# A change to a kernel

A Trainium2 kernel in raw Bass. Each change is traced through the code before it is run; then its result is given, and at the end why.

## The inputs

From the reference program:

~~~python
D_MODEL = 1024
BATCH = 1
SEQ = 512
DEPTH = 1
N_META = 16
D_CONV_GRP = D_MODEL
CONV_WIDTH = 3
CONV_HEADS = 8
SSD_HEADS = 16
SSD_HEAD_DIM = 64
D_SSD = SSD_HEADS * SSD_HEAD_DIM
SSD_GROUPS = 4
D_STATE = 128
SSD_CONV = 4
CHUNK = 128
D_MIX = D_CONV_GRP + D_SSD
SSD_XBC = D_SSD + 2 * SSD_GROUPS * D_STATE
D_IN_PROJ = 3 * D_CONV_GRP + D_SSD + SSD_XBC + SSD_HEADS
N_EXPERTS = 32
TOP_K = 4
D_FF = D_MODEL
SWIGLU_ALPHA = 1.702
SWIGLU_LIMIT = 7.0
MOE_BLOCK = 128
EPS = 1e-5
kernel_name = "hymba_conv_ssd_moe_layer"
_drawn_inputs = setup_inputs
def setup_inputs(seed: int = 0) -> dict:
    key = jax.random.key(seed)
    ks = jax.random.split(key, 24)
    f32 = jnp.float32
    nrm = lambda k, shp, s: jax.random.normal(k, shp, f32) * s
    dt = jnp.exp(jax.random.uniform(ks[9], (DEPTH, SSD_HEADS), f32)
                 * (jnp.log(0.1) - jnp.log(0.001)) + jnp.log(0.001))
    return {
        "x": nrm(ks[0], (BATCH, SEQ, D_MODEL), 1.0),
        "meta_tokens": nrm(ks[1], (N_META, D_MODEL), 1.0),
        "norm_mix_w": 1.0 + nrm(ks[2], (DEPTH, D_MODEL), 0.02),
        "w_in": nrm(ks[3], (DEPTH, D_MODEL, D_IN_PROJ), D_MODEL ** -0.5),
        "conv_short_w": nrm(ks[4], (DEPTH, CONV_WIDTH, D_CONV_GRP), CONV_WIDTH ** -0.5),
        "conv_norm_w": 1.0 + nrm(ks[5], (DEPTH, D_CONV_GRP), 0.02),
        "ssd_conv_w": nrm(ks[6], (DEPTH, SSD_CONV, SSD_XBC), SSD_CONV ** -0.5),
        "ssd_conv_b": nrm(ks[7], (DEPTH, SSD_XBC), 0.01),
        "ssd_dt_bias": dt + jnp.log(-jnp.expm1(-dt)),
        "ssd_a_log": jnp.log(jax.random.uniform(ks[8], (DEPTH, SSD_HEADS), f32, 1.0, 16.0)),
        "ssd_d": 1.0 + nrm(ks[10], (DEPTH, SSD_HEADS), 0.1),
        "ssd_norm_w": 1.0 + nrm(ks[11], (DEPTH, D_SSD), 0.02),
        "w_out": nrm(ks[12], (DEPTH, D_MIX, D_MODEL), D_MIX ** -0.5),
        "norm_ffn_w": 1.0 + nrm(ks[13], (DEPTH, D_MODEL), 0.02),
        "router_w": nrm(ks[14], (DEPTH, D_MODEL, N_EXPERTS), D_MODEL ** -0.5),
        "router_b": nrm(ks[15], (DEPTH, N_EXPERTS), 0.01),
        "w_gate_up": nrm(ks[16], (DEPTH, N_EXPERTS, D_MODEL, 2 * D_FF), D_MODEL ** -0.5),
        "b_gate_up": nrm(ks[17], (DEPTH, N_EXPERTS, 2 * D_FF), 0.01),
        "w_down": nrm(ks[18], (DEPTH, N_EXPERTS, D_FF, D_MODEL), D_FF ** -0.5),
        "b_down": nrm(ks[19], (DEPTH, N_EXPERTS, D_MODEL), 0.01),
        "norm_final_w": 1.0 + nrm(ks[20], (D_MODEL,), 0.02),
    }
def setup_inputs(seed=0):
    import zlib
    import numpy as np
    out = dict(_drawn_inputs(seed))
    spreads = {}
    factors = {'b_gate_up': 8.0, 'b_down': 8.0, 'norm_final_w': 2.946}
    for name, (base, spread) in spreads.items():
        noise = np.random.default_rng([zlib.crc32(name.encode()), seed]).standard_normal(out[name].shape)
        drawn = base * np.exp(spread * noise) if base else spread * noise
        out[name] = __import__('jax').numpy.asarray(drawn.astype(out[name].dtype))
    for name, factor in factors.items():
        out[name] = (out[name] * factor).astype(out[name].dtype)
    return out
~~~

## The kernel

This version passes the check below. Parts that the changes do not touch are left out, as marked.

~~~python
from contextlib import ExitStack
import numpy as np
import concourse.bass as bass
from concourse import mybir
F32 = mybir.dt.float32
F32R = mybir.dt.float32r
BF16 = mybir.dt.bfloat16
I32 = mybir.dt.int32
U32 = mybir.dt.uint32
ALU = mybir.AluOpType
ACT = mybir.ActivationFunctionType
AX_X = mybir.AxisListType.X
ds = bass.ds
P = 128
D = 1024
KC = D // P
META = 16
SEQ = 512
LEN = META + SEQ
TT = SEQ // P
# ... lines 21 to 23 left out
XBC_TILES = 16
EXPERTS, TOPK = 32, 4
EPS = 1e-5
ALPHA, LIMIT = 1.702, 7.0
BLOCK = 96
# ... lines 29 to 31 left out
LIST = 2 * EXPERTS
PAD = 4096
GU, DN = 8, 4
TURNS = "GGGGDDGGDDGGDDDD"
PIECE = KC * 256
PIECES = GU + DN
LANES, LANE = 4, 32
GRANULES = BLOCK // LANE
QUARTER = D // LANES
FF_LANE = D // LANES
FF_BLOCKS = FF_LANE // LANE
# ... lines 43 to 56 left out
        self.eng, self.sem, self.before, self.n = eng, sem, 0, 0
    def done(self, ins):
        ins.then_inc(self.sem, 1)
        self.n += 1
# ... lines 61 to 64 left out
        self.before, self.n = i * per + self.start, 0
    def leave(self, times):
        assert self.n == self.per, (self.n, self.per)
        self.before, self.n = self.start + self.per * times, 0
def build(nc, xT_d, xrow_d, par_d, wdt_d, win_d, wout_d, rows_d, rw_d, rb_d, moe_d, bgu_d, bd_d, out_d):
    ctx = ExitStack()
    with ctx:
# ... lines 72 to 86 left out
        late_a = sb("reg_a", [P, XBC_TILES * LEN])
# ... lines 88 to 92 left out
        moe_f = sb("moe_f", [P, (2 + 2 * KC) * SEQ])
# ... lines 94 to 107 left out
        def slot(s):
            return ring[:, s * PIECE:(s + 1) * PIECE] if s < SLOTS else ring2[:, (s - SLOTS) * PIECE:(s - SLOTS + 1) * PIECE]
        def two_slots(h):
            s = 2 * h
            return ring[:, s * PIECE:(s + 2) * PIECE] if s < SLOTS else ring2[:, (s - SLOTS) * PIECE:(s - SLOTS + 2) * PIECE]
# ... lines 113 to 115 left out
        def view(region, at, *shape):
            n = int(np.prod(shape))
            v = region[:, at:at + n]
            if len(shape) == 2:
                v = v.rearrange("p (a b) -> p a b", a=shape[0])
            if len(shape) == 3:
                v = v.rearrange("p (a b c) -> p a b c", a=shape[0], b=shape[1])
            return v
# ... lines 124 to 159 left out
        lane_sums = view(late_a, 7840, P)
        stack = view(late_a, 8288, EXPERTS)
        slot_iota1 = view(late_a, 8320, BLOCK)
        own = view(late_a, 8416, TT, 2)
        chosen1 = view(late_a, 6848, TT, BLOCK)
        x_first = view(late_a, 5824, D)
# ... lines 166 to 177 left out
        x0T = view(moe_f, 8448, KC, BLOCK)
        def turned_out(hf):
            return x_first[0:BLOCK, :].rearrange("p (b l r) -> p l b r", b=KC, l=LANES)[:, 2 * hf:2 * hf + 2]
        posb = view(late_a, 4608, TT, EXPERTS)
        picked = view(late_a, 4736, TOPK, EXPERTS)
        logit = view(late_a, 4864, EXPERTS)
        flag = view(late_a, 4928, EXPERTS, BLOCKS_MAX - 1)
        cum = view(late_a, 5120, EXPERTS * (BLOCKS_MAX - 1))
        hit = view(late_a, 5312, EXPERTS * (BLOCKS_MAX - 1))
        hit2 = view(late_a, 5504, EXPERTS * (BLOCKS_MAX - 1))
        gm = view(late_a, 5696, TT, EXPERTS)
        xg = view(moe_f, 5120, GRANULES, QUARTER)
        y_sb = view(moe_f, 1024, GRANULES, QUARTER)
        xT = view(moe_f, 1792, KC, BLOCK)
        glu, up, sig = (view(moe_f, 2560 + n * FF_BLOCKS * BLOCK, FF_BLOCKS, BLOCK) for n in range(3))
# ... lines 193 to 208 stand in the diff
        dtk = sb("dtk", [P, 3 * (P + LANE)])
        eps_col = sb("eps_col", [P, 1])
        dec = sb("dec", [P, HEADS])
        ident = sb("ident", [P, P])
        ones = sb("ones", [P, P])
        mask = sb("mask", [P, P])
        lt_bf = sb("lt_bf", [P, P], BF16)
        ones_bf = sb("ones_bf", [P, P], BF16)
# ... lines 217 to 228 left out
        gates = sb("gates", [P, TT * TOPK])
        small = sb("small", [P, 8])
        cnt = sb("cnt", [P, EXPERTS])
        pos_f = sb("pos_f", [P, TT * TOPK])
        pos_i = sb("pos_i", [P, TT * TOPK], U32)
        val = sb("val", [P, TT * TOPK * 2], I32)
        more_f = sb("more_f", [P, 4])
        more_i = sb("more_i", [P, 4], I32)
        blocks = sb("blocks", [P, 2 * LIST + 6], I32)
# ... lines 238 to 243 stand in the diff
        xT_in = [sem(f"xT_in{n}") for n in range(4)]
        par_in, rows_in, router_in = sem("par_in"), sem("rows_in"), sem("router_in")
        w_in = [sem(f"w_in{s}") for s in range(PIECES)]
        extra_in = [sem("extra_in0"), sem("extra_in1"), sem("extra_in2")]
        consts = sem("consts")
        table_filled, acs_out, acs_in = sem("table_filled"), sem("acs_out"), sem("acs_in")
        eps_ready, warm_ready, sqa_ready, sqv_ready = (
# ... lines 251 to 283 left out
        idx_in, idx_moved, x_in, xT_ready, lane_ready = (
            sem("idx_in"), sem("idx_moved"), sem("x_in"), sem("xT_ready"), sem("lane_ready"))
        bias_in, bias_ready = sem("bias_in"), sem("bias_ready")
        gu_used, dn_used, gu_free, glu_ready, sig_ready, act_ready = (
            sem("gu_used"), sem("dn_used"), sem("gu_free"), sem("glu_ready"), sem("sig_ready"), sem("act_ready"))
        gate_raw, up_ready, lin_ready = sem("gate_raw"), sem("up_ready"), sem("lin_ready")
        y_ready, y_out, y_room = sem("y_ready"), sem("y_out"), sem("y_room")
        bd_in, gm_ready, gmT_done, gmT_ready, bias_done = (
            sem("bd_in"), sem("gm_ready"), sem("gmT_done"), sem("gmT_ready"), sem("bias_done"))
        yk_in, o_sum, o_ms, o_ready, out_out = (
            [[sem(f"yk_in{n}_{hf}") for n in range(TT)] for hf in range(2)], sem("o_sum"), sem("o_ms"), sem("o_ready"), sem("out_out"))
        diag_ready, part_done = sem("diag_ready"), sem("part_done")
# ... lines 296 to 298 left out
        A_TILES, A_ITER = 4, XBC_TILES // 4
        B_TILES, B_USES = 6, 8
        TD_B = XBC_TILES
        TD_C = TD_B + B_USES * TT
        WT_B = XBC_TILES
        WT_C = WT_B + B_TILES * TT
        FREE_C = 1 + XBC_TILES // 2 + 4 * TT
# ... lines 306 to 312 stand in the diff
        def pair(k, hf, n):
            return bank[:, 2 * (k % 2) + hf, 0:n]
        def col(name, at, n=1):
            return par[:, ds(PAR[name] + at, n)]
        def tap_conv(t, k):
            return par[:, ds(t * 4 + (PAR["ssd_conv"] + k), 1)]
        block = ctx.enter_context(nc.Block())
        @block.sync
        def _(sp):
# ... lines 322 to 325 left out
            sp.dma_start(slot(0)[:, 0:KC * 256], win_d[0]).then_inc(w_in[0], 16)
            sp.dma_start(slot(1)[:, 0:KC * 256], win_d[1]).then_inc(w_in[1], 16)
# ... lines 328 to 330 left out
            def hold(sem, value):
                sp.wait_ge(sem, value)
                sp.sem_inc(sp_passed, 1)
            with sp.Fori(1, A_ITER) as i:
                for s in range(2):
                    hold(wl_ready, i * A_TILES - 1 + s)
                    sp.dma_start(slot(s)[:, 0:KC * 256], win_d[ds(2 * i + s, 1)]).then_inc(w_in[s], 16)
            def second(i, waits):
                for s in range(3):
                    if waits:
                        hold(wl_ready, WT_B + (i * B_TILES - B_TILES) + 4 + s)
                    elif s < 2:
                        sp.wait_ge(wl_ready, WT_B - 1 + s)
                    sp.dma_start(slot(s)[:, 0:KC * 256], win_d[ds(8 + 3 * i + s, 1)]).then_inc(w_in[s], 16)
# ... lines 345 to 356 left out
            for s in range(4):
                if s < 3:
                    sp.wait_ge(wl_ready, WT_B + B_TILES * (TT - 1) + 4 + s)
                sp.dma_start(slot(s)[:, 0:KC * 256], win_d[8 + 3 * TT + s]).then_inc(w_in[s], 16)
            sp.wait_ge(y_done, TT)
            def wout(r, s):
                sp.dma_start(slot(s)[:, 0:2 * D], wout_d[r]).then_inc(w_in[s], 16)
# ... lines 364 to 378 left out
            for q in range(2):
                sp.dma_start(slot(q), one_piece(0, q)).then_inc(w_in[q], 16)
            for m in range(TT):
                if m == TT - 1:
                    for n in range(4):
                        sp.wait_ge(wout_used, 5 + n)
                        for q in (2 + n, SLOTS + n):
                            sp.dma_start(slot(q), one_piece(0, q)).then_inc(w_in[q], 16)
                    for q in range(SLOTS + 4, PIECES):
                        sp.dma_start(slot(q), one_piece(0, q)).then_inc(w_in[q], 16)
                    sp.dma_start(bias, bgu_d).then_inc(bias_in, 16)
                    sp.dma_start(y_last[BLOCK:P, :], bd_d).then_inc(bd_in, 16)
# ... lines 391 to 405 left out
            def pair_of(e, h):
                return moe_d[ds(e, 1), h].rearrange("o p w -> (o p) w")
            def gate_up_pair(j, e, h):
                hold(gu_used, j * GU + (2 * h + 2 - GU))
                sp.dma_start(two_slots(h), pair_of(e, h)).then_inc(w_in[2 * h + 1], 16)
            def down_pair(j, e, h):
                hold(dn_used, j * DN + (DN + 2 * h + 2 - GU))
                sp.dma_start(two_slots(h), pair_of(e, h)).then_inc(w_in[2 * h + 1], 16)
# ... lines 414 to 419 left out
            hold(gu_used, 4)
            sp.dma_start(slot(3), one_piece(1, 3)).then_inc(w_in[3], 16)
            for h in (2, 3):
                gate_up_pair(1, 1, h)
            for h, used in enumerate((2, GU + 4)):
                hold(gu_used, used)
                sp.dma_start(two_slots(h), pair_of(2, h)).then_inc(w_in[2 * h + 1], 16)
# ... lines 427 to 430 left out
            with sp.Fori(3, EXPERTS) as j:
                weights(j, j, j - 1)
            sp.wait_ge(list_in, 16)
            n_blocks = sp.value_load(blocks[0:1, 2 * LIST + 4:2 * LIST + 5], min_val=EXPERTS, max_val=LIST - 1)
            def expert_of(j):
                return sp.value_load(blocks[0:1, ds(2 * j + 1, 1)], min_val=0, max_val=EXPERTS - 1)
            with sp.If(n_blocks > EXPERTS):
# ... lines 438 to 449 stand in the diff
            for m in range(TT - 1):
                sp.wait_ge(o_ready, m + 1)
                sp.dma_start(out_d[m * P:(m + 1) * P, :], o_sb[m]).then_inc(out_out, 16)
            for hf in range(2):
                c = slice(hf * 512, (hf + 1) * 512)
                sp.wait_ge(o_ready, TT + hf)
                sp.dma_start(out_d[(TT - 1) * P:, c], o_sb[TT - 1][:, c]).then_inc(out_out, 16)
            sp.wait_ge(out_out, 16 * (TT + 1))
        @block.gpsimd
        def _(pool):
            steps = Steps(pool, pool_steps)
            g = nc.gpsimd
            steps.done(g.memset(ones[:, :], 1.0))
            steps.done(g.memset(ident[:, :], 0.0))
# ... lines 464 to 466 left out
            steps.done(g.memset(pad_tile, PAD * LANES))
            steps.done(g.memset(blocks[:, :], 0))
            steps.settled()
            g.affine_select(out=ident[:, :], in_=ident[:, :], compare_op=ALU.not_equal, fill=1.0, base=0,
# ... lines 471 to 475 left out
            for t, pattern, base in ((iota_e, [[1, EXPERTS]], 0), (iota_cap, [[CAPACITY, EXPERTS]], 0),
                                     (blk_base, [[CAPACITY, EXPERTS], [BLOCK, BLOCKS_MAX - 1]], BLOCK),
# ... lines 478 to 483 left out
            g.iota(v3[:, :, :, 0], pattern=[[P * LANES, TT], [0, TOPK]], base=0, channel_multiplier=LANES).then_inc(consts, 1)
            g.iota(v3[:, :, :, 1], pattern=[[P * TOPK * LANES, TT], [LANES, TOPK]], base=0, channel_multiplier=TOPK * LANES).then_inc(consts, 1)
# ... lines 486 to 491 left out
            def hold(*waits):
                for sem, value in waits:
                    pool.wait_ge(sem, value)
                pool.sem_inc(pool_passed, 1)
# ... lines 496 to 501 left out
            with pool.Fori(1, TT) as i:
                hold((state_ready, i + 1))
                g.tensor_copy(chunk, xbc[:, :, ds(i * P + META, P)]).then_inc(chunk_ready, 1)
# ... lines 505 to 511 left out
            for m in range(TT):
                pool.wait_ge(pos_ready, m + 1)
                for k in range(TOPK):
                    c = m * TOPK + k
# ... lines 516 to 520 left out
            pool.wait_ge(table_out, 16 * TT * TOPK)
            for s in n2_out:
                pool.wait_ge(s, 16 * TT // 2)
            n2_parts = n2_d.rearrange("t (l x) -> (t l) x", l=LANES)
            yk_parts = yk_d.rearrange("t (l x) -> (t l) x", l=LANES)
            def list_rows(base):
                for l in range(LANES):
                    pool.dma_start(idx_raw[l * LANE:(l + 1) * LANE, :],
                                   table_d[ds(base, BLOCK), :].rearrange("(b a g) t -> a b (g t)", a=PARTS, g=GRANULES)
                                   ).then_inc(idx_in, 16)
            def lane_rows():
                return g.tensor_tensor(idx_next[:, :], idx_raw[:, :], lane_off[:, :], ALU.add)
            def gather():
                for n in range(GRANULES):
                    g.indirect_dma_start(out=xg[:, n, :], out_offset=None, in_=n2_parts,
                                         in_offset=bass.IndirectOffsetOnAxis(
                                             ap=idx_next[:, 2 * n:2 * n + 1].bitcast(U32), axis=0),
                                         bounds_check=SEQ * LANES - 1, oob_is_err=False).then_inc(x_in, 16)
            def scatter():
                for n in range(GRANULES):
                    g.indirect_dma_start(out=yk_parts, in_=y_sb[:, n, :], in_offset=None,
                                         out_offset=bass.IndirectOffsetOnAxis(
                                             ap=idx_now[:, 2 * n + 1:2 * n + 2].bitcast(U32), axis=0),
# ... lines 544 to 550 stand in the diff
            lane_rows().then_inc(idx_moved, 1)
            pool.wait_ge(idx_moved, 1)
            gather()
            move_rows(mid2, idx_next)
            list_rows(0)
            pool.wait_ge(idx_in, 2 * 16 * LANES)
            g.tensor_tensor(idx_now[:, :], idx_raw[:, :], lane_off[:, :], ALU.add).then_inc(idx_moved, 1)
            pool.wait_ge(idx_moved, 3)
            list_rows(CAPACITY)
            pool.wait_ge(idx_in, 3 * 16 * LANES)
            g.tensor_tensor(mid1[:, :], idx_raw[:, :], lane_off[:, :], ALU.add).then_inc(idx_moved, 1)
            pool.wait_ge(idx_moved, 4)
            list_rows(3 * CAPACITY)
            pool.wait_ge(list_in, 16)
            n_blocks = pool.value_load(blocks[0:1, 2 * LIST + 4:2 * LIST + 5], min_val=EXPERTS, max_val=LIST - 1)
            pool.wait_ge(x_in, 16 * GRANULES)
            pool.wait_ge(idx_in, 4 * 16 * LANES)
            lane_rows().then_inc(idx_moved, 1)
            pool.wait_ge(idx_moved, 5)
            pool.sem_inc(y_room, 1)
            pool.wait_ge(first_done, 2)
            for q in range(GRANULES):
# ... lines 573 to 579 stand in the diff
                list_rows(base)
                hold((y_ready, j + 2))
                scatter()
                hold((idx_in, j * (16 * LANES) + 80 * LANES), (x_in, j * (16 * GRANULES) + 32 * GRANULES),
                     (y_out, j * (16 * GRANULES) + 16 * GRANULES))
                pool.sem_inc(y_room, 1)
                move_rows(idx_now, mid1)
                hold((idx_moved, j * 4 + 6))
                move_rows(mid1, mid2)
                hold((idx_moved, j * 4 + 7))
                move_rows(mid2, idx_next)
                hold((idx_moved, j * 4 + 8))
                lane_rows().then_inc(idx_moved, 1)
                hold((idx_moved, j * 4 + 9))
        @block.scalar
        def _(act):
# ... lines 596 to 605 left out
            a.activation(t1.rearrange("p (h l) -> p h l", h=2), bank[:, 0:2, 0:HALF], ACT.Sqrt, scale=1.0 / D,
                         bias=eps_col[:, 0:1]).then_inc(rs_root, 1)
            def split(n, done, s, t, here=None):
                if here is not None:
                    act.wait_ge(w_in[s], here)
                if done is not None:
                    act.wait_ge(tile_done, done)
                a.copy(w_hi[:, n % 2, :], slot(s)[:, t * KC * P:(t + 1) * KC * P]).then_inc(wh_ready, 1)
            split(0, None, 0, 0, 16)
            split(1, None, 1, 0, 16)
            for c in range(KC):
                act.wait_ge(norm_ready, c + 1)
                a.copy(n_hi[:, c, :], nT[:, c, :]).then_inc(nh_ready, 1)
# ... lines 619 to 654 left out
            a.copy(b_tok[0:META, :, :].rearrange("p g n -> p (g n)"), bank[0:META, 6, :]).then_inc(meta_b, 1)
            with act.Fori(0, TT) as i:
# ... lines 657 to 672 left out
                a.copy(b_tok.rearrange("p g n -> p (g n)"), bank[:, 6, :]).then_inc(b_ready, 1)
# ... lines 674 to 693 left out
            def out_high(r):
                act.wait_ge(w_in[WOUT_SLOT[r]], 16 * WOUT_USE[r])
# ... lines 696 to 698 left out
                a.copy(out_hi(r), slot(WOUT_SLOT[r])).then_inc(out_hi_ready, 1)
            def y_high(t):
# ... lines 701 to 707 left out
                a.copy(y_hi(t), y_tile(t)).then_inc(y_hi_ready, 1)
# ... lines 709 to 761 left out
            def route(m, turned=False):
# ... lines 763 to 766 left out
                a.copy(lane_sums, bank[:, 2 * m, 0:P]).then_inc(part_ready, 1)
                act.wait_ge(top_ready, m + 1)
                a.activation(gates[:, m * TOPK:(m + 1) * TOPK], top[:, 0:TOPK], ACT.Exp, bias=small[:, 4:5],
# ... lines 770 to 778 left out
            a.copy(turned_out(0), bank[0:BLOCK, 0, :].rearrange("p (l b r) -> p l b r", l=2, b=KC)).then_inc(first_kept[0], 1)
            act.wait_ge(first_done, 2)
            act.wait_ge(first_turned, 2)
            a.copy(turned_out(0), bank[0:BLOCK, 3, :].rearrange("p (l b r) -> p l b r", l=2, b=KC)).then_inc(first_kept[0], 1)
            act.wait_ge(gmT_done, 1)
            a.copy(last_of[BLOCK:P, :], bank[0:EXPERTS, 4, :]).then_inc(gmT_ready, 1)
            act.sem_inc(y_ready, 1)
            def sigmoid(j):
                act.wait_ge(glu_ready, j + 1)
                a.activation(sig, glu, ACT.Sigmoid, scale=ALPHA).then_inc(sig_ready, 1)
            def evict(j):
                act.wait_ge(dn_used, j * DN + 3 * DN)
                act.wait_ge(y_room, j + 1)
                y = bank[:, 3:5, :].rearrange("p a b -> p (a b)")
                a.copy(y_sb.rearrange("p g x -> p (g x)"), y[:, 0:GRANULES * QUARTER]).then_inc(y_ready, 1)
# ... lines 794 to 810 stand in the diff
        @block.vector
        def _(dve):
            steps = Steps(dve, dve_steps)
            v = nc.vector
            roots = [0]
            def rooted(base=None):
                roots[0] += 1
# ... lines 818 to 832 left out
            def split(n, count, s, t):
                dve.wait_ge(wh_ready, count)
                v.tensor_tensor(w_lo[:, n % 2, :], slot(s)[:, t * KC * P:(t + 1) * KC * P],
# ... lines 836 to 868 left out
            for lo, hi in ((0, P), (P, P + META)):
                v.tensor_tensor_scan(acs_t[:, lo:hi], ones[:, 0:hi - lo], da_t[:, lo:hi], 0.0,
                                     ALU.mult, ALU.add).then_inc(acs_ready, 1)
# ... lines 872 to 882 left out
            v.tensor_copy(dtk[0:META, 3 * P:], bank[0:META, 7, 3 * P:3 * (P + LANE)]).then_inc(dtk_ready, 1)
# ... lines 884 to 886 left out
            v.tensor_tensor(xw[0:META, :, :], bank[0:META, 4:6, :].rearrange("p a (h d) -> p (a h) d", d=HD),
                            dtk[0:META, 3 * P + LANE:3 * P + LANE + HEADS].unsqueeze(2).to_broadcast([META, HEADS, HD]), ALU.mult).then_inc(meta_x, 1)
# ... lines 889 to 904 left out
            for l in range(LANES):
                v.memset(lane_off[l * LANE:(l + 1) * LANE, :], l).then_inc(lane_ready, 1)
# ... lines 907 to 920 left out
            def chunk_step(i, third=True):
# ... lines 922 to 987 left out
                v.tensor_tensor(state.rearrange("p h d -> p (h d)"), state.rearrange("p h d -> p (h d)"),
                                bank[:, 6:8, :].rearrange("p a b -> p (a b)"), ALU.add).then_inc(state_ready, 1)
# ... lines 990 to 1068 left out
            def residual(m):
# ... lines 1070 to 1074 left out
                v.tensor_tensor(h2[:, m, :], x_res[:, m % 2, :], bank[:, 2 * m:2 * m + 2, :].rearrange("p a b -> p (a b)"),
                                ALU.add).then_inc(h2_ready, 1)
            def root_mean(m):
                dve.wait_ge(h2_ss, m + 1)
                v.tensor_scalar(small[:, m:m + 1], small[:, m:m + 1], 1.0 / D, EPS, ALU.mult, ALU.add).then_inc(rs_raw, 1)
# ... lines 1080 to 1088 left out
            def choose(m):
# ... lines 1090 to 1104 left out
                dve.wait_ge(hot_ready, (m + 1) * TOPK)
# ... lines 1106 to 1112 left out
            def gated(m):
# ... lines 1114 to 1116 left out
                gm = gates[:, m * TOPK:(m + 1) * TOPK]
                steps.done(v.tensor_scalar(gm, gm, small[:, 6:7], None, ALU.mult))
            def place(m):
# ... lines 1120 to 1132 left out
                v.tensor_copy(pos_i[:, m * TOPK:(m + 1) * TOPK], pm).then_inc(pos_ready, 1)
# ... lines 1134 to 1150 left out
            v.tensor_copy(turned_out(1), bank[0:BLOCK, 1, :].rearrange("p (l b r) -> p l b r", l=2, b=KC)).then_inc(first_kept[1], 1)
# ... lines 1152 to 1159 left out
            dve.sem_inc(gu_free, 1)
            dve.sem_inc(act_ready, 1)
            dve.wait_ge(first_done, 2)
            v.tensor_copy(turned_out(1), bank[0:BLOCK, 4, :].rearrange("p (l b r) -> p l b r", l=2, b=KC)).then_inc(first_kept[1], 1)
# ... lines 1164 to 1203 left out
            def x_transposed(n):
                dve.wait_ge(x_in, n * (16 * GRANULES) - 32 * GRANULES)
                v.transpose(xT.rearrange("p b (g r) -> p g b r", g=GRANULES),
                            xg.rearrange("p g (b r) -> p g b r", r=LANE)).then_inc(xT_ready, 1)
# ... lines 1208 to 1210 left out
            up_bias = bias.rearrange("p (n k b) -> p n k b", k=2, b=FF_BLOCKS)[:, :, 1, :]
            v.tensor_scalar(up_bias, up_bias, 1.0, None, ALU.add).then_inc(bias_ready, 1)
            dve.wait_ge(bias_ready, 1)
            def activations(j, e, follows=True, at=0, last=False):
                def bias_col(k, b):
                    return bias[:, ds(e * (2 * FF_BLOCKS) + (k * FF_BLOCKS + b), 1)]
                gate, lin = (bank[:, at:at + GRANULES, k * FF_LANE:(k + 1) * FF_LANE].rearrange("p g (b r) -> p g b r", r=LANE)
                             for k in range(2))
                dve.wait_ge(gu_used, j * GU + GU)
                dve.wait_ge(act_ready, j + 1)
                v.transpose(glu.rearrange("p b (g r) -> p g b r", g=GRANULES), gate).then_inc(gate_raw, 1)
                v.transpose(up.rearrange("p b (g r) -> p g b r", g=GRANULES), lin).then_inc(gu_free, 1)
                if follows:
                    x_transposed(j + 2)
                dve.wait_ge(gate_raw, j + 1)
                for b in range(FF_BLOCKS):
                    ins = v.tensor_scalar(glu[:, b, :], glu[:, b, :], bias_col(0, b), LIMIT, ALU.add, ALU.min)
                ins.then_inc(glu_ready, 1)
                dve.wait_ge(gu_free, j + 2)
                for b in range(FF_BLOCKS):
                    ins = v.tensor_scalar(up[:, b, :], up[:, b, :], bias_col(1, b), 1.0 - LIMIT, ALU.add, ALU.max)
                ins.then_inc(up_ready, 1)
                dve.wait_ge(up_ready, j + 1)
                dve.wait_ge(glu_ready, j + 1)
                v.scalar_tensor_tensor(up, up, 1.0 + LIMIT, glu, ALU.min, ALU.mult).then_inc(lin_ready, 1)
                dve.wait_ge(lin_ready, j + 1)
                dve.wait_ge(sig_ready, j + 1)
                if not last:
                    dve.wait_ge(dn_used, j * DN + 2 * DN)
                v.tensor_tensor(act_last if last else act_t, up, sig, ALU.mult).then_inc(act_ready, 1)
            activations(0, 0, False)
            dve.wait_ge(list_in, 16)
# ... lines 1243 to 1290 stand in the diff
                steps.settled()
# ... lines 1292 to 1302 stand in the diff
                    total(m + 1)
                scale(m)
        @block.tensor
        def _(pe):
            mm = nc.tensor.matmul
            def wtile(s, c, t):
                return slot(s)[:, (t * KC + c) * P:(t * KC + c + 1) * P]
            def mm3(out, n, c, first, width):
                for m, (w, x) in enumerate(((w_hi, n_hi), (w_hi, n_lo), (w_lo, n_hi))):
                    ins = mm(out, w[:, n % 2, c * P:(c + 1) * P], x[:, c, first:first + width],
                             start=c == 0 and m == 0, stop=c == KC - 1 and m == 2)
                return ins
            def warmth(n):
                for _ in range(n):
                    mm(bank[:, 6, :], warm[:, 0:P], warm, start=True, stop=True)
# ... lines 1318 to 1320 left out
            for c in range(KC):
# ... lines 1322 to 1325 left out
                for hf in range(2):
                    ins = mm(bank[:, hf, 0:HALF], ones[:, :], sq8[:, c, hf * HALF:(hf + 1) * HALF],
# ... lines 1328 to 1330 left out
            def part(t, w, x, c, first, last):
                for hf in range(2):
                    ins = mm(pair(t, hf, HALF), w[:, t, c * P:(c + 1) * P], x[:, c, hf * HALF:(hf + 1) * HALF],
                             start=first, stop=last)
# ... lines 1335 to 1430 left out
            def head_squares(i, t):
                pe.wait_ge(sq_ready, i * 2 + (1 + t))
                pe.wait_ge(free[t], i * 4 + FREE0 + 3)
                mm(pair(t, 0, SEQ), ones[:, :], sqb[:, t, 0:SEQ], start=True, stop=True).then_inc(tile_done, 1)
# ... lines 1435 to 1508 left out
            def logits(m):
                pe.wait_ge(part_ready, m + 1)
                pe.wait_ge(stack_ready, 1)
                mm(bank[:, 2 * m + 1, 0:EXPERTS], lane_sums, stack, start=True, stop=True).then_inc(logit_done, 1)
            def rank(m):
                pe.wait_ge(hot_ready, (m + 1) * TOPK)
# ... lines 1515 to 1584 left out
            def lanes(first_bank, width, x, at, w, first, last):
                out = bank[:, first_bank:first_bank - (-GRANULES * width // 512), :].rearrange("p a b -> p (a b)")
                for g in range(GRANULES):
                    opens = first and g * width % 512 == 0
                    for l in range(LANES):
                        ins = mm(out[l * LANE:(l + 1) * LANE, g * width:(g + 1) * width],
                                 x[:, at, g * LANE:(g + 1) * LANE], w[:, l * width:(l + 1) * width],
                                 start=opens, stop=last, skip_group_check=True)
                return ins
            def alone_here(q, uses):
                pe.wait_ge(w_in[q], 16 * (HELD[q] + uses))
            def pair_here(j, h):
                pe.wait_ge(w_in[2 * h + 1], j * 16 + 16 * (HELD[2 * h + 1] + int(h > 0)))
            def gate_up(j, x=xT, between=None, at=0):
                pe.wait_ge(xT_ready, j + 1)
                if at == 0:
                    pe.wait_ge(gu_free, j + 1)
                for q in range(GU):
# ... lines 1603 to 1609 left out
                    lanes(at, 2 * FF_LANE, x, q, extra[q] if apart else slot(q), q == 0, q == GU - 1).then_inc(gu_used, 1)
                    if between is not None and q == 4:
                        between()
            def gate_up_piece(j, q):
                if q == 0:
                    pe.wait_ge(xT_ready, j + 1)
                    pe.wait_ge(gu_free, j + 1)
                if q % 2 == 0:
                    pair_here(j, q // 2)
                lanes(0, 2 * FF_LANE, xT, q, slot(q), q == 0, q == GU - 1).then_inc(gu_used, 1)
            def down_block(j, b):
                q = GU + b // 2
                if b == 0:
                    pe.wait_ge(act_ready, j + 2)
                    pe.wait_ge(y_ready, j + 1)
# ... lines 1625 to 1627 left out
                if b % 2:
                    ins.then_inc(dn_used, 1)
# ... lines 1630 to 1638 left out
            def down(j, moved=0, x=act_t):
                pe.wait_ge(act_ready, j + 2)
                pe.wait_ge(y_ready, j + 1)
                for q in range(GU, PIECES):
                    s = q - moved
                    if j is FIRST:
                        alone_here(s, 1)
                    elif s % 2 == 0:
                        pair_here(j + 1 if moved else j, s // 2)
                    for u in range(2):
                        b = 2 * (q - GU) + u
                        ins = lanes(3, QUARTER, x, b, slot(s)[:, u * D:(u + 1) * D], b == 0, b == FF_BLOCKS - 1)
                    ins.then_inc(dn_used, 1)
# ... lines 1652 to 1655 left out
            pe.sem_inc(dn_used, 2 * DN)
            pe.wait_ge(gm_ready, 1)
            for m in range(TT):
                ins = nc.tensor.transpose(bank[0:EXPERTS, 4, m * P:(m + 1) * P], gm[:, m, :], ident[:, :])
            ins.then_inc(gmT_done, 1)
            pe.wait_ge(xT_half, 4)
            gate_up(SECOND, at=5)
            pe.wait_ge(gmT_ready, 1)
# ... lines 1664 to 1698 stand in the diff
    a = {k: np.asarray(x) for k, x in inputs.items()}
    def chunks(w):
        return w.reshape(-1, P, w.shape[-1]).transpose(1, 0, 2)
    def tiled(w):
        return w.reshape(KC, P, 2, P).transpose(1, 2, 0, 3).reshape(P, -1)
    def columns(x):
        return x.reshape(-1, P).T
    x = a["x"].reshape(SEQ, D)
# ... lines 1707 to 1716 left out
    par[:, PAR["norm_lanes"]:][:, :8] = a["norm_ffn_w"][0].reshape(LANES, KC, LANE).transpose(0, 2, 1).reshape(P, KC)
    for l in range(LANES):
        par[l * LANE:l * LANE + HEADS, PAR["dt_bias"]] = a["ssd_dt_bias"][0]
        par[l * LANE:l * LANE + HEADS, PAR["a_log"]] = a["ssd_a_log"][0]
    w_in = a["w_in"][0]
    c_b, c_c, c_x, z, xbc = 0, D, 2 * D, 3 * D, 4 * D
# ... lines 1723 to 1726 left out
    win = np.stack([tiled(np.concatenate([w_in[:, m:m + P], w_in[:, n:n + P]], axis=1)) for m, n in pairs])
    wdt = np.zeros((P, KC, LANE), np.float32)
    wdt[:, :, :HEADS] = chunks(w_in[:, 6 * D:6 * D + HEADS])
    wdt = wdt.reshape(P, -1)
    wout = a["w_out"][0].reshape(8, 2, P, D).transpose(0, 2, 1, 3).reshape(8, P, 2 * D)
    rows = np.broadcast_to(np.concatenate([a["norm_ffn_w"][0], a["norm_final_w"]]), (P, 2 * D))
# ... lines 1733 to 1752 left out
~~~

## The check

Each version is built for the chip and then run in the instruction-level simulator with its race detector on. The run must end, and the outputs must be finite and agree with the reference within bounds. A version can fail by a data race, a semaphore race, a deadlock, NaN or inf, wrong values, a read of memory that it has not written, or a refusal by the build. The simulator fills memory that was never written with NaN and refuses most reads of bytes that still belong to an earlier tile.

## Change 1, to the kernel above

~~~diff
--- before.py
+++ after.py
@@ -193,16 +193,18 @@
         bias = view(moe_f, 6144, EXPERTS * 2 * FF_BLOCKS)
         act_t = view(moe_f, 7680, FF_BLOCKS, BLOCK)
         act_last = view(moe_f, 8448, FF_BLOCKS, BLOCK)
-        def y_of(l, n):
+        def y_of(l, n, first_bank):
             at = n * QUARTER
-            return bank[l * LANE:(l + 1) * LANE, 3 + at // 512, at % 512:at % 512 + QUARTER]
+            return bank[l * LANE:(l + 1) * LANE, first_bank + at // 512, at % 512:at % 512 + QUARTER]
         def yk(m, hf):
             return slot(GU - DN + 2 * m + hf).rearrange("p (k d) -> p k d", k=2)
         y_last = view(moe_f, 6656, D)
+        y_prev = view(moe_f, 2560, D)
         last_gate = view(late_a, 6336, TT, P)
+        prev_gate = view(late_a, 5824, TT, P)
+        prev_of = view(moe_f, 1792, SEQ)
         tok_iota = view(late_a, 7456, SEQ)
         last_of = view(late_a, 6848, SEQ)
-        diag = view(moe_f, 2560, TT * 2, P)
         o_sb = [view(r, n * D, D) for r in (reg_b, reg_x) for n in range(2)]
         par = sb("par", [P, PAR_W])
         wdt = view(reg_x, 0, KC * LANE)
@@ -238,6 +240,7 @@
         idx_raw = sb("idx_raw", [P, GRANULES * 2], I32)
         idx_next = sb("idx_next", [P, GRANULES * 2], I32)
         idx_kept = [sb(f"idx_kept{n}", [P, GRANULES * 2], I32) for n in range(2)]
+        mid1, mid2 = idx_kept
         idx_now = sb("idx_now", [P, GRANULES * 2], I32)
         lane_off = sb("lane_off", [P, GRANULES * 2], I32)
         bank = ctx.enter_context(nc.psum_tensor("bank", [P, 8, 512], F32))
@@ -306,7 +309,7 @@
         FREE0 = 1 + XBC_TILES // 2
         WOUT_SLOT = [4, 5, 0, 1, 2, 3, 4, 5]
         WOUT_USE = [1, 1, 10, 10, 6, 2, 2, 2]
-        PART_BANK = [0, 6, 2, 4]
+        PART_BANKS = [(3, 4), (5, 6), (1, 2), (0, 7)]
         HELD = [10, 10, 6, 2, 2, 2] + [0] * (PIECES - SLOTS)
         Z_AT = [(0, 0), (1, 0), (0, 1), (1, 1), (2, 0), (2, 1), (3, 0), (3, 1)]
         Z_USE = [9, 9, 5, 1]
@@ -438,12 +441,15 @@
                 with sp.Fori(EXPERTS, n_blocks) as j:
                     weights(j, expert_of(j), expert_of(j - 1))
             last = expert_of(n_blocks - 1)
+            ahead = sp.value_load(blocks[0:1, 2 * LIST + 5:2 * LIST + 6], min_val=EXPERTS - 1, max_val=LIST - 2)
+            for h in range(DN // 2):
+                hold(gu_used, ahead * GU + (2 * h + 2))
+                sp.dma_start(two_slots(h), pair_of(last, GU // 2 + h)).then_inc(w_in[2 * h + 1], 16)
+            hold(y_room, ahead)
             hold(gu_used, n_blocks * GU)
-            for h in range(DN // 2):
-                sp.dma_start(two_slots(h), pair_of(last, GU // 2 + h)).then_inc(w_in[2 * h + 1], 16)
-            ahead = sp.value_load(blocks[0:1, 2 * LIST + 5:2 * LIST + 6], min_val=EXPERTS - 1, max_val=LIST - 2)
-            hold(y_out, ahead * (16 * GRANULES))
             for m in range(TT):
+                if m >= 2:
+                    hold(dn_used, n_blocks * DN + (2 * m - 2))
                 rows = yk_d.rearrange("(t k) d -> t k d", k=TOPK)[m * P:(m + 1) * P]
                 for hf in range(2):
                     sp.dma_start(yk(m, hf), rows[:, 2 * hf:2 * hf + 2, :]).then_inc(yk_in[hf][m], 16)
@@ -544,7 +550,6 @@
                                          bounds_check=TOPK * SEQ * LANES - 1, oob_is_err=False).then_inc(y_out, 16)
             def move_rows(to, of):
                 g.tensor_copy(to[:, :], of[:, :]).then_inc(idx_moved, 1)
-            mid1, mid2 = idx_kept
             list_rows(2 * CAPACITY)
             pool.wait_ge(lane_ready, LANES)
             pool.wait_ge(idx_in, 16 * LANES)
@@ -573,7 +578,7 @@
                 g.iota(tok_iota[q * LANE:(q + 1) * LANE, :], pattern=[[LANES, SEQ]], base=q, channel_multiplier=0,
                        allow_small_or_imprecise_dtypes=True).then_inc(slot_iota_ready, 1)
             pool.wait_ge(slot_iota_ready, 2 + GRANULES)
-            with pool.Fori(0, n_blocks - 1) as j:
+            with pool.Fori(0, n_blocks - 2) as j:
                 hold((xT_ready, j + 3))
                 gather()
                 base = pool.value_load(blocks[0:1, ds(2 * j + 8, 1)], min_val=0, max_val=EXPERTS * CAPACITY)
@@ -794,17 +799,25 @@
             sigmoid(0)
             act.wait_ge(list_in, 16)
             n_blocks = act.value_load(blocks[0:1, 2 * LIST + 4:2 * LIST + 5], min_val=EXPERTS, max_val=LIST - 1)
-            with act.Fori(1, n_blocks) as j:
+            ahead = act.value_load(blocks[0:1, 2 * LIST + 5:2 * LIST + 6], min_val=EXPERTS - 1, max_val=LIST - 2)
+            with act.Fori(1, ahead) as j:
                 sigmoid(j)
                 evict(j - 1)
+            sigmoid(ahead)
+            act.wait_ge(act_ready, n_blocks + 1)
+            act.wait_ge(dn_used, n_blocks * DN + DN)
+            for l in range(LANES):
+                for n in range(GRANULES):
+                    ins = a.copy(y_prev[n * LANE:(n + 1) * LANE, l * QUARTER:(l + 1) * QUARTER], y_of(l, n, 3))
+            ins.then_inc(y_ready, 1)
             act.wait_ge(dn_used, n_blocks * DN + 2 * DN)
             for l in range(2):
                 for n in range(GRANULES):
-                    ins = a.copy(y_last[n * LANE:(n + 1) * LANE, l * QUARTER:(l + 1) * QUARTER], y_of(l, n))
+                    ins = a.copy(y_last[n * LANE:(n + 1) * LANE, l * QUARTER:(l + 1) * QUARTER], y_of(l, n, 0))
             ins.then_inc(y_ready, 1)
             a.activation(small[:, 7:8], ones[:, 0:1], ACT.Sqrt).then_inc(rs_root, 1)
             for m in range(TT):
-                act.wait_ge(o_sum, m + 1)
+                act.wait_ge(o_sum, m + 1 + m // (TT - 1))
                 a.activation(junk, o_sb[m], ACT.Square, accum_out=small[:, m:m + 1]).then_inc(h2_ss, 1)
                 act.wait_ge(o_ms, m + 1)
                 a.activation(small[:, m:m + 1], small[:, m:m + 1], ACT.Sqrt).then_inc(rs_root, 1)
@@ -1243,48 +1256,49 @@
             n_blocks = dve.value_load(blocks[0:1, 2 * LIST + 4:2 * LIST + 5], min_val=EXPERTS, max_val=LIST - 1)
             last = dve.value_load(blocks[0:1, ds((n_blocks - 1) * 2 + 1, 1)], min_val=0, max_val=EXPERTS - 1)
             steps.settled()
+            prev = dve.value_load(blocks[0:1, ds((n_blocks - 2) * 2 + 1, 1)], min_val=0, max_val=EXPERTS - 1)
             for m in range(TT):
                 v.tensor_scalar(last_gate[:, m, :], ident[:, :], gm[:, m, ds(last, 1)], None, ALU.mult).then_inc(diag_ready, 1)
+                v.tensor_scalar(prev_gate[:, m, :], ident[:, :], gm[:, m, ds(prev, 1)], None, ALU.mult).then_inc(diag_ready, 1)
             def expert_of(j):
                 return dve.value_load(blocks[0:1, ds(2 * j + 1, 1)], min_val=0, max_val=EXPERTS - 1)
             activations(1, 1, at=5)
             ahead = dve.value_load(blocks[0:1, 2 * LIST + 5:2 * LIST + 6], min_val=EXPERTS - 1, max_val=LIST - 2)
             with dve.Fori(2, ahead) as j:
                 activations(j, expert_of(j))
-            activations(ahead, last, last=True)
+            activations(ahead, last, False, last=True)
             roots[0] += 1
-            dve.wait_ge(act_ready, n_blocks + 1)
-            for m in range(TT):
-                for k in range(2):
-                    v.tensor_scalar(diag[:, 2 * m + k, :], ident[:, :], gates[:, m * TOPK + k:m * TOPK + k + 1], None, ALU.mult
-                                    ).then_inc(diag_ready, 1)
-            dve.wait_ge(idx_moved, n_blocks * 4 + 1)
-            for n in range(GRANULES):
-                p = slice(n * LANE, (n + 1) * LANE)
-                steps.done(v.tensor_copy(pos_f[p, 0:1], idx_now[p, 2 * n:2 * n + 1]))
+            dve.wait_ge(idx_moved, ahead * 4 + 1)
+            for at, idx in ((0, mid1), (1, idx_now)):
+                for n in range(GRANULES):
+                    p = slice(n * LANE, (n + 1) * LANE)
+                    steps.done(v.tensor_copy(pos_f[p, at:at + 1], idx[p, 2 * n:2 * n + 1]))
             steps.settled()
             dve.wait_ge(slot_iota_ready, 2 + GRANULES)
-            dve.wait_ge(bias_done, 1)
-            v.scalar_tensor_tensor(last_of[0:BLOCK, :], tok_iota[0:BLOCK, :], pos_f[0:BLOCK, 0:1], bank[0:BLOCK, 7, :],
-                                   ALU.is_equal, ALU.mult).then_inc(diag_ready, 1)
-            dve.wait_ge(dn_used, n_blocks * DN + 2 * DN)
-            for l in range(2, LANES):
-                for n in range(GRANULES):
-                    ins = v.tensor_copy(y_last[n * LANE:(n + 1) * LANE, l * QUARTER:(l + 1) * QUARTER], y_of(l, n))
-            ins.then_inc(diag_ready, 1)
+            dve.wait_ge(bias_done, 2)
+            dve.wait_ge(gu_used, n_blocks * GU)
+            for at, to, of in ((0, 7, last_of), (1, 6, prev_of)):
+                v.scalar_tensor_tensor(of[0:BLOCK, :], tok_iota[0:BLOCK, :], pos_f[0:BLOCK, at:at + 1], bank[0:BLOCK, to, :],
+                                       ALU.is_equal, ALU.mult).then_inc(diag_ready, 1)
             def rows(m):
-                dve.wait_ge(yk_in[1][m], 16)
                 acc = h2[:, m, :]
-                for k in range(2, TOPK):
-                    steps.done(v.scalar_tensor_tensor(o_sb[m], yk(m, 1)[:, k - 2, :], gates[:, m * TOPK + k:m * TOPK + k + 1], acc,
+                for k in range(TOPK):
+                    if k % 2 == 0:
+                        dve.wait_ge(yk_in[k // 2][m], 16)
+                    steps.done(v.scalar_tensor_tensor(o_sb[m], yk(m, k // 2)[:, k % 2, :], gates[:, m * TOPK + k:m * TOPK + k + 1], acc,
                                                       ALU.mult, ALU.add))
                     steps.settled()
                     acc = o_sb[m]
             def total(m):
                 dve.wait_ge(part_done, m + 1)
-                b = PART_BANK[m]
-                v.tensor_tensor(o_sb[m], o_sb[m], bank[:, b:b + 2, :].rearrange("p a b -> p (a b)"), ALU.add
-                                ).then_inc(o_sum, 1)
+                if m < TT - 1:
+                    b = PART_BANKS[m][0]
+                    v.tensor_tensor(o_sb[m], o_sb[m], bank[:, b:b + 2, :].rearrange("p a b -> p (a b)"), ALU.add
+                                    ).then_inc(o_sum, 1)
+                else:
+                    for hf, b in enumerate(PART_BANKS[m]):
+                        c = slice(hf * 512, (hf + 1) * 512)
+                        v.tensor_tensor(o_sb[m][:, c], o_sb[m][:, c], bank[:, b, :], ALU.add).then_inc(o_sum, 1)
             def scale(m):
                 rooted()
                 steps.done(v.reciprocal(small[:, m:m + 1], small[:, m:m + 1]))
@@ -1292,11 +1306,16 @@
                 for c in ([slice(0, D)] if m < TT - 1 else [slice(0, 512), slice(512, D)]):
                     v.scalar_tensor_tensor(o_sb[m][:, c], o_sb[m][:, c], small[:, m:m + 1], w_fin[:, c], ALU.mult, ALU.mult
                                            ).then_inc(o_ready, 1)
-            rows(0)
+            for m in range(TT - 1):
+                rows(m)
+            dve.wait_ge(dn_used, n_blocks * DN + 2 * DN)
+            for l in range(2, LANES):
+                for n in range(GRANULES):
+                    ins = v.tensor_copy(y_last[n * LANE:(n + 1) * LANE, l * QUARTER:(l + 1) * QUARTER], y_of(l, n, 0))
+            ins.then_inc(diag_ready, 1)
+            rows(TT - 1)
             total(0)
             for m in range(TT):
-                if m + 1 < TT:
-                    rows(m + 1)
                 dve.wait_ge(h2_ss, TT + m + 1)
                 v.tensor_scalar(small[:, m:m + 1], small[:, m:m + 1], 1.0 / D, EPS, ALU.mult, ALU.add).then_inc(o_ms, 1)
                 if m + 1 < TT:
@@ -1664,35 +1683,45 @@
             down(FIRST)
             pe.wait_ge(list_in, 16)
             n_blocks = pe.value_load(blocks[0:1, 2 * LIST + 4:2 * LIST + 5], min_val=EXPERTS, max_val=LIST - 1)
-            pe.wait_ge(diag_ready, TT)
+            pe.wait_ge(diag_ready, 2 * TT)
             pe.wait_ge(gu_free, 3)
-            for m in range(TT):
-                ins = mm(bank[0:BLOCK, 7, m * P:(m + 1) * P], ones[:, 0:BLOCK], last_gate[:, m, :], start=m == 0, stop=m == TT - 1,
-                         skip_group_check=True)
-            ins.then_inc(bias_done, 1)
+            for to, of in ((7, last_gate), (6, prev_gate)):
+                for m in range(TT):
+                    ins = mm(bank[0:BLOCK, to, m * P:(m + 1) * P], ones[:, 0:BLOCK], of[:, m, :], start=m == 0, stop=m == TT - 1,
+                             skip_group_check=True)
+                ins.then_inc(bias_done, 1)
             ahead = pe.value_load(blocks[0:1, 2 * LIST + 5:2 * LIST + 6], min_val=EXPERTS - 1, max_val=LIST - 2)
             with pe.Fori(2, ahead) as j:
                 woven(j)
             gate_up(ahead)
             down(ahead - 1)
-            down(n_blocks - 1, GU, act_last)
+            pe.wait_ge(act_ready, n_blocks + 1)
+            pe.wait_ge(gu_free, n_blocks + 1)
+            for q in range(DN):
+                if q % 2 == 0:
+                    pair_here(n_blocks, q // 2)
+                for u in range(2):
+                    ins = lanes(0, QUARTER, act_last, 2 * q + u, slot(q)[:, u * D:(u + 1) * D], q + u == 0, 2 * q + u == FF_BLOCKS - 1)
+                ins.then_inc(dn_used, 1)
+            def from_prev(m):
+                pe.wait_ge(y_ready, n_blocks)
+                pe.wait_ge(diag_ready, 2 * TT + 2)
+                for hf, b in enumerate(PART_BANKS[m]):
+                    mm(bank[:, b, :], prev_of[0:BLOCK, m * P:(m + 1) * P], y_prev[0:BLOCK, hf * 512:(hf + 1) * 512], start=True, stop=False)
+            def from_last(m):
+                pe.wait_ge(y_ready, n_blocks + 1)
+                pe.wait_ge(diag_ready, 2 * TT + 3)
+                for hf, b in enumerate(PART_BANKS[m]):
+                    ins = mm(bank[:, b, :], last_of[:, m * P:(m + 1) * P], y_last[:, hf * 512:(hf + 1) * 512], start=False, stop=True)
+                ins.then_inc(part_done, 1)
             pe.wait_ge(bd_in, 16)
-            pe.wait_ge(diag_ready, 3 * TT + 1)
-            for m in range(TT):
-                if m == TT - 1:
-                    pe.wait_ge(y_ready, n_blocks + 1)
-                    pe.wait_ge(diag_ready, 3 * TT + 2)
-                pe.wait_ge(yk_in[0][m], 16)
-                for k in range(2):
-                    for hf in range(2):
-                        mm(bank[:, PART_BANK[m] + hf, :], diag[:, 2 * m + k, :], yk(m, 0)[:, k, hf * 512:(hf + 1) * 512],
-                           start=k == 0, stop=False)
-                pe.wait_ge(y_ready, n_blocks + 1)
-                pe.wait_ge(diag_ready, 3 * TT + 2)
-                for hf in range(2):
-                    ins = mm(bank[:, PART_BANK[m] + hf, :], last_of[:, m * P:(m + 1) * P], y_last[:, hf * 512:(hf + 1) * 512],
-                             start=False, stop=True)
-                ins.then_inc(part_done, 1)
+            from_prev(0)
+            from_prev(1)
+            from_last(0)
+            from_last(1)
+            for m in range(2, TT):
+                from_prev(m)
+                from_last(m)
 def kernel(**inputs):
     import concourse.bacc as bacc
     from concourse.bass_utils import run_bass_kernel_spmd
~~~

### Trace

1. The hunks, in order.
   - Views: `y_of` gains `first_bank`. New `y_prev` is moe_f 2560..3584, `prev_gate` is late_a 5824..6336, `prev_of` is moe_f 1792..2304. `diag` goes.
   - `mid1, mid2` move to the outer scope.
   - `PART_BANKS` is (3,4), (5,6), (1,2), (0,7).
   - sp: last down weights load earlier, the `y_out` wait becomes `y_room`, and the later yk loads gain `dn_used` holds.
   - Pool loop ends one trip earlier.
   - act: the loop ends at `ahead`, then `y_prev` copies, `y_last` from banks 0 and 1, and a new `o_sum` value.
   - dve: `prev_gate`, two index columns, `prev_of`, all four k in `rows`, `total(3)` in halves, new order.
   - pe: two gate broadcasts (banks 7, 6), last down in banks 0 and 1, `from_prev` and `from_last`.

2. Pool trips, with n = n_blocks and ahead = n-1 as the passing tail uses it. Do the index tiles name the right blocks? Before the loop `idx_now` is block 0, `mid1` block 1, `mid2` block 2, `idx_next` block 3. Trip j scatters block j and shifts each by one. Trips 0..n-3 leave `idx_now` = n-2 and `mid1` = n-1. The dve pairs `(0, mid1)` with bank 7 and `last_gate`, and `(1, idx_now)` with bank 6 and `prev_gate`. These agree. `idx_moved` ends at 5+4(n-2) = 4n-3, and the dve waits `ahead * 4 + 1` = 4n-3, the full total.

3. Does pool still receive its counts? Its last trip j=n-3 waits `xT_ready` n. `activations(ahead-1)` does `x_transposed(n)`, which supplies n. That transpose waits `x_in` 48(n-2), while pool has issued one gather plus those of trips 0..n-4 before it, which is n-2. The dropped `follows` at `ahead` would have produced only an unused tile. `gate_up(ahead)` waits `xT_ready` n, which is met. For n=32 trips are 0..29, the middle trip j=15 waits 18, the last 32.

4. y_ready: 1 from `act.sem_inc`, plus evictions 0..n-3, gives n-1. Pool's last trip waits j+2 = n-1, and `down(ahead - 1)` waits n-1. The y_prev copies raise it to n and y_last to n+1, which are the values of `from_prev` and `from_last`.

5. dn_used: 8 initially, so block j ends at 4(j+3). Block n-2 ends at 4n+4, which is `n_blocks * DN + DN`. Block n-1 ends at 4n+8, which is `n_blocks * DN + 2 * DN`. Both waits name the full count.

6. y_prev lies over `glu` (2560..3328) and the start of `up` (3328..4096). Can they still be read? act waits `act_ready` n+1, incremented by the final product of `up` and `sig`, which follows the `glu` reads by way of `lin_ready`. act's own sigmoid is covered through `sig_ready`. Nothing printed writes glu later. Closed by that wait.

7. prev_of lies over `xT` (1792..2560). The last reader is `gate_up(ahead)`, ending at gu_used 8n, and the dve waits `n_blocks * GU`. The last writer is the dve itself and the pe consumed that output. y_sb ends at 1792, so the scatter source does not overlap.

8. prev_gate lies over the first half of `x_first` (5824..6848), whose second half already carries last_gate. `turned_out` interleaves lanes over both halves, and both gates are written at one place after `activations(0, 0, False)`. The lines reading x_first are left out; the printed ones show no later reader. gm ends at 5824, so its reads do not overlap the write.

9. diag_ready: two per m gives 8, and pe waits `2 * TT`. The masks give 9 and 10; the y_last copies give 11. `from_prev` waits 10, `from_last` waits 11. bias_done reaches 2 and the dve waits 2.

10. Bank 6 as a gate bank. `gate_up(SECOND, at=5)` fills banks 5, 6 and 7; `gu_free` is 1, then 2, then 3 after `activations(1, 1, at=5)`. pe waits 3 before writing banks 7 and 6. The loop's gate-up uses 0..2 and down uses 3, 4, so both broadcasts survive in the printed code. `warmth` also writes bank 6, with its calls left out. Each broadcast starts once, at m=0, in its own bank.

11. Last down in banks 0 and 1. pe waits `gu_free` n+1, the total after the last gate-up read, and `act_ready` n+1 for act_last. `lanes` starts at g=0 and g=2 in each lane's quadrant. The g=1 columns find cleared bits and overwrite, which is the rule the Trainium skill's PSUM page gives. Block index 2q+u runs 0..7 with stop at 7. act reads partitions 0..63 and dve 64..127: different quadrants, which that page says may be accessed together.

12. Tail banks. m=0 takes 3 and 4 after y_ready n, so y_prev has been read out. m=1 takes 5 (free since gu_free 3) and 6 (read before diag_ready 10). m=2 and 3 follow `from_last(0)`, which waited y_ready n+1 and diag_ready 11, so banks 0 and 1 are read. Bank 2 is freed by gu_free, bank 7 by diag_ready 9. Each pair starts with `from_prev` at K=96 and adds with `from_last`; the two open groups sit in different banks.

13. Weights. The sp loads slots 0,1 at gu_used 8(n-1)+2 and 2,3 at +4, exactly when `gate_up(ahead)` has used them. `pair_here(n_blocks, q // 2)` expects the same w_in value as the old moved call.

14. yk loads. m=0,1 use slots 4..7, freed by gu_used 8n. m=2 uses 8,9: block n-2's first pair ends at 4n+2, the hold's value. m=3 uses 10,11 and holds 4n+4. A load is 2 x 1024 elements, the piece size. The `y_room` wait for n-1 follows pool's wait for y_out 48(n-2), the full total, so every scatter has landed.

15. Are yk_d rows of block n-2, no longer scattered, readable? The old kernel also left the last block's rows unscattered, and that block's expert is dynamic, so a fill of only fixed rows could not serve. The fill itself is left out. The skipped block is added by `from_prev`, once.

16. Is there a cycle? dve `rows(2)` needs dn_used 4n+2, from `down(ahead - 1)`, which needs act_ready n and y_ready n-1, both earlier. The yk load for `rows(3)` needs dn_used 4n+4. `from_last(0)` needs the y_last copies, placed before `rows(TT - 1)`. act needs nothing from dve past act_ready before its y_last copies. No cycle.

17. Mask values: `tok_iota` is 4t+q, and the entry at partition granule n carries lane n, so equality holds for one token. Padding at 4·4096 lies above 2047. pos_f column 1 is settled before use. `prev` reads entry 2(n-2)+1, the expert field. gm of either expert is the same gate that the removed yk path applied.

18. Final sums. o_sum is 1, 2, 3, then 5; act waits 1, 2, 3, and 3+1+1 = 5. `total` reads pairs 3-4, 5-6, 1-2 as adjacent banks, and 0 and 7 singly. o_ready and out_out are unchanged. o_sb[1] and o_sb[2] are written earlier than before, over reg_b and reg_x. No printed tail reader of those regions remains, though `junk` and `w_fin` have their places left out.

19. No fault follows from the printed lines. The riskiest new access is the y_prev write over glu and up, closed by `act.wait_ge(act_ready, n_blocks + 1)`. What remains is the unseen placing of `junk` and the x_first readers. The forecast is a pass.

Verdict before the run: it passes the check (chance of passing: 83 in 100).

### Result

The version passed the check.

## Why change 1 passed

A near version deadlocked:

~~~text
DeadlockException: Deadlock detected!
simulate(): machine quiescent with 31 timeline(s) still parked — deadlock:
  core 0 I-1334: parked on SemWait { wait: SyncWait { sync_type: semaphore, id: 243, ant_name: Some("o_sum"), wait_mode: sem_ge_imm, wait_value: Some(1), wait_reg: None }, receive_overhead_ns: 8 }
  core 0 I-3047: parked on SemWait { wait: SyncWait { sync_type: semaphore, id: 212, ant_name: Some("idx_moved"), wait_mode: sem_ge_reg, wait_value: None, wait_reg: Some("DVE_tmp_3044") }, receive_overhead_ns: 7 }
[cut]
~~~

From that version to this one:

~~~diff
--- before.py
+++ after.py
@@ -442,9 +442,9 @@
                     weights(j, expert_of(j), expert_of(j - 1))
             last = expert_of(n_blocks - 1)
+            ahead = sp.value_load(blocks[0:1, 2 * LIST + 5:2 * LIST + 6], min_val=EXPERTS - 1, max_val=LIST - 2)
             for h in range(DN // 2):
-                hold(gu_used, n_blocks * GU + (2 * h + 2 - GU))
+                hold(gu_used, ahead * GU + (2 * h + 2))
                 sp.dma_start(two_slots(h), pair_of(last, GU // 2 + h)).then_inc(w_in[2 * h + 1], 16)
-            ahead = sp.value_load(blocks[0:1, 2 * LIST + 5:2 * LIST + 6], min_val=EXPERTS - 1, max_val=LIST - 2)
-            hold(y_out, ahead * (16 * GRANULES) - 16 * GRANULES)
+            hold(y_room, ahead)
             hold(gu_used, n_blocks * GU)
             for m in range(TT):
@@ -1269,5 +1269,5 @@
             activations(ahead, last, False, last=True)
             roots[0] += 1
-            dve.wait_ge(idx_moved, ahead * 4 + 3)
+            dve.wait_ge(idx_moved, ahead * 4 + 1)
             for at, idx in ((0, mid1), (1, idx_now)):
                 for n in range(GRANULES):
~~~

The place where it could most easily have broken is the handoff of the two index tiles to VectorE. GpSimd raises `idx_moved` five times before its loop. Each trip of `pool.Fori(0, n_blocks - 2)` then raises it four times. With n blocks the total is 5 + 4(n-2) = 4n-3. The wait `dve.wait_ge(idx_moved, ahead * 4 + 1)`, with `ahead` = n-1, asks for exactly 4n-3. By then `idx_now` holds block n-2 and `mid1` block n-1.

The near version waited for `ahead * 4 + 3` = 4n-1, two more than GpSimd ever gives. Its message shows I-3047 parked on `idx_moved` with a value in `DVE_tmp_3044`, which fits that wait. I-1334 waits for `o_sum` at 1. Only `total` raises that semaphore, later on the stuck VectorE stream.

The SyncE lines also differ but did not stop it: the old `y_out` value was 48(n-2), which the n-2 scatters reach, and the two `gu_used` formulas are equal. `hold(y_room, ahead)` asks for 1 + (n-2) = n-1, which is also reached, after GpSimd's own full `y_out` wait.

The rule is that a `wait_ge` must not exceed the sum of all increments. It comes from counting in the code, and the message agrees.

The trace in hindsight. The forecast was right. Step 2 decided it: it counted `idx_moved` to 4n-3 and matched the wait exactly. Steps 3, 4 and 14 did the same for `xT_ready`, `y_ready` and `y_out`. 

Steps 8, 10, 15, 17 and 18 rested partly on left-out lines: the readers of `x_first`, the `warmth` calls, the fill of `yk_d`, the gate tile `gm`, and the places of `junk` and `w_fin`. The pass settles those doubts for the simulated input. It does not settle the chip (not run).

To carry over. When a change shortens a loop that raises a semaphore, recount the increments before the loop plus those of all trips and any made after it, and compare the sum with each wait placed after the loop on other engines. Check at that same value which block each shifted index tile holds.
